# A change to a kernel

A Trainium2 kernel in raw Bass. Each change is traced through the code before it is run; then its result is given, and at the end why.

## The inputs

From the reference program:

~~~python
D_MODEL = 1024
BATCH = 1
SEQ = 1024
DEPTH = 1
N_META = 16
EPS = 1e-6
N_BRANCH = 4
POOL_WINDOWS = (2, 4, 8, 16)
POOL_GROUP = 64
POOL_W = POOL_GROUP * 4
MLA_HEADS = 8
QK_NOPE = 64
QK_ROPE = 32
V_DIM = 64
Q_RANK = 256
KV_RANK = 128
ROPE_THETA = 10000.0
MLA_W = MLA_HEADS * V_DIM
Q_BLOCK = 128
CONF_W = 256
CONF_K = 31
SC_W = 256
SC_K = 3
IN_SPLITS = (POOL_W, POOL_W,
             Q_RANK, KV_RANK, QK_ROPE, MLA_W,
             2 * CONF_W, CONF_W,
             3 * SC_W, SC_W,
             N_BRANCH * D_MODEL)
IN_W = sum(IN_SPLITS)
N_MEM = 256
D_MIX = D_MODEL
ML_HEADS = 4
ML_DH = D_MIX // 2 // ML_HEADS
ML_W = ML_HEADS * ML_DH
ML_CHUNK = 64
CONV_W = 4
FX_HEADS = 8
FX_DH = (D_MIX - ML_W) // FX_HEADS
FX_W = FX_HEADS * FX_DH
X_HEADS = 4
X_DH = D_MODEL // X_HEADS
D_FF = 4 * D_MODEL
IN_SIZES = (2 * ML_W, ML_W, ML_W, ML_HEADS, ML_HEADS, FX_W, FX_W, FX_W, FX_HEADS)
IN_COLS = 4 * ML_W + 2 * ML_HEADS + 3 * FX_W + FX_HEADS
def setup_inputs(seed=0):
    out = dict(first_inputs(seed))
    for name, value in second_inputs(seed + 1).items():
        if name != "x":
            out[name + "_2"] = value
    return out
def setup_inputs(seed=0):
    import zlib
    import numpy as np
    out = dict(_drawn_inputs(seed))
    spreads = {}
    factors = {'gate_bias': 8.0,
     'q_norm_g': 8.0,
     'kv_norm_g': 8.0,
     'conf_dw_b': 4.3,
     'conf_ln_g': 2.965,
     'conf_ln_b': 7.571,
     'ml_conv_b_2': 8.0,
     'ml_b_i_2': 64.0,
     'ml_b_f_2': 42.072,
     'fx_b_f_2': 34.928,
     'ln_x_2': 6.886,
     'ln_mem_2': 4.911}
    for name, (base, spread) in spreads.items():
        noise = np.random.default_rng([zlib.crc32(name.encode()), seed]).standard_normal(out[name].shape)
        drawn = base * np.exp(spread * noise) if base else spread * noise
        out[name] = __import__('jax').numpy.asarray(drawn.astype(out[name].dtype))
    for name, factor in factors.items():
        out[name] = (out[name] * factor).astype(out[name].dtype)
    return out
~~~

## The kernel

This version passes the check below. Parts that the changes do not touch are left out, as marked.

~~~python
from contextlib import ExitStack, contextmanager
import numpy as np
import concourse.bass as bass
from concourse import mybir
F32 = mybir.dt.float32
F32R = mybir.dt.float32r
ALU = mybir.AluOpType
ACT = mybir.ActivationFunctionType
AX = mybir.AxisListType
ds = bass.ds
P = 128
D = 1024
KT = D // P
S = 1024
ST = S // P
META = 16
L = META + S
HB = 512
# ... lines 19 to 43 left out
FIRST = {}
_n = 0
for _name, _it, _w in SEGMENTS:
    FIRST[_name] = _n
# ... lines 48 to 63 left out
class Steps:
    def __init__(self, order, banks, first):
        self.order, self.first = order, first
# ... lines 67 to 70 left out
        for st in range(16):
            self.cum.append(self.cum[-1] + self.chunks[st % ST])
        self.per = self.cum[16]
        self.bank = banks
        self.width = [-(-n // HB) for n in self.keys]
    def of(self, st):
        j = st % ST
        return st // ST, self.order[j], self.keys[j], self.blocks[j], self.chunks[j]
# ... lines 79 to 87 left out
TILES = (4, 5, 6, 7, 0, 1, 2, 3)
HALVES = {"w_o": 0, "ml_v": 2, "fx_v": 3, "w_out": 4, "w_xo": 6, "ffn": 8}
class Chain:
# ... lines 91 to 97 left out
    def loop(self, i, iterations, per):
        n0 = self.n
        self.base, self.n = i * per + n0, 0
        yield
        assert self.n == per, (self.n, per)
        self.base, self.n = 0, n0 + iterations * per
def block_kernel(nc, x_d, meta_d, units_d, vecs_d, grows_d, consts_d, rope_d, poolw_d, mem_d, out_d):
# ... lines 105 to 112 left out
    with ctx:
# ... lines 114 to 117 left out
        A_hi = sb("A_hi", [P, KT, L], F32R)
        A_lo = sb("A_lo", [P, KT, L], F32R)
# ... lines 120 to 126 left out
        stat = sb("stat", [P, 96])
# ... lines 128 to 223 left out
        x_q = ar("x_q", 16384, [P, 2, S])
        x_p = ar("x_p", 24576, [P, 4, 256])
        x_pT = ar("x_pT", 28672, [P, 2, S])
        x_vh = ar("x_vh", 36864, [P, 2, 256])
        x_o = ar("x_o", 38912, [P, KT, S])
# ... lines 229 to 239 left out
        ps = ctx.enter_context(nc.psum_tensor("ps", [P, 8, HB], F32))
        def pair(k):
            return ps[:, 2 * k:2 * k + 2, :]
        w_landed = [sem("w_landed0"), sem("w_landed1")]
        w_hi_ready, w_lo_ready, unit_done = sem("w_hi_ready"), sem("w_lo_ready"), sem("unit_done")
# ... lines 245 to 256 left out
        def asems(tag, more):
            return {k: sem(f"{tag}_{k}") for k in ("projA", "aux", "qk", "negmax", "p", "t", "pt", "pv", "o", "oT", "res",
# ... lines 259 to 266 left out
        sp_hi, sp_lo = sem("split_hi"), sem("split_lo")
# ... lines 268 to 271 left out
        sw = {k: sem(f"sweep_{k}") for k in ("ml_v", "fx_v", "w_out", "w_xo", "ffn")}
# ... lines 273 to 278 left out
        xa = {k: sem(f"xa_{k}") for k in ("k", "v", "q", "sc", "nm", "p", "pn", "t", "pt", "vh", "o", "out")}
# ... lines 280 to 326 left out
        def _(pe):
# ... lines 328 to 339 left out
            def unit(n, slot, k, meta_bank=None):
                pe.wait_ge(w_lo_ready, n + 1)
                outs = halves(k)
                if meta_bank is not None:
                    outs = outs + [(ps[:, meta_bank, 0:META], slice(0, META))]
                passes(outs, slot, 0, range(KT), P, A_hi, A_lo).then_inc(unit_done, 1)
# ... lines 346 to 376 left out
            def lead_out(name, n0, units, pairs=(0, 1), half=0):
                pe.wait_ge(s_norm["lo"], NORM_END[name])
                for u in range(units):
                    passes(halves(pairs[u])[half:half + 1], (n0 + u) % 2, 0, range(KT), P, A_hi, A_lo).then_inc(unit_done, 1)
# ... lines 381 to 428 left out
            passes([(ps[:, 5, 0:META], slice(0, META))], slot, 0, range(KT), P, A_hi, A_lo).then_inc(unit_done, 1)
# ... lines 430 to 440 left out
            def attention(i, s, steps, q, k, v_of, p, pT, rows, head_ready, turn_ready):
                first, per, cum = steps.first, steps.per, steps.cum
                def scores(st):
                    hh, qb, n, _, _ = steps.of(st)
# ... lines 445 to 455 left out
                def turn(st, cs):
# ... lines 457 to 459 left out
                    for c in cs:
                        g = cum[st] + c
                        if g >= 2:
                            pe.wait_ge(s["pt"], i * per + (g - 1))
# ... lines 464 to 471 left out
                def values(st):
                    hh, qb, _, nb, _ = steps.of(st)
                    pe.wait_ge(s["pt"], i * per + cum[st + 1])
# ... lines 475 to 501 left out
            with pe.Fori(0, 4) as i:
# ... lines 503 to 535 left out
                passes([(ps[:, 5, :], slice(META, META + HB)), (ps[:, 6, :], slice(META + HB, L))],
                       (n0 + 1) % 2, 0, range(KT), P, A_hi, A_lo).then_inc(unit_done, 1)
# ... lines 538 to 623 left out
            def sweep(name, split, hi, lo, off, evac, tiles=TILES, free=None):
                n0 = FIRST[name]
                for kp in range(4):
                    pe.wait_ge(sp_lo, SPLIT[split] + 2 * kp + 2)
                    sweep_unit(n0 + kp, (n0 + kp) % 2, kp, hi, lo, off, tiles=tiles, free=free)
                for kp in range(4):
                    sweep_unit(n0 + 4 + kp, (n0 + kp) % 2, kp, hi, lo, off,
                               free=lambda o: pe.wait_ge(evac, tiles.index(TILES[o]) + 1))
# ... lines 632 to 646 left out
            pe.wait_ge(sw["ml_v"], 4)
# ... lines 648 to 655 left out
            for u in range(2):
                pe.wait_ge(sw["ml_v"], 6 + 2 * u)
# ... lines 658 to 703 left out
            for kp in range(4):
                sweep_unit(n0 + kp, (n0 + kp) % 2, kp, A_hi, A_lo, META, tiles=range(ST),
                           free=lambda o: pe.wait_ge(ml["osig"], 4) if o == 4 else
                           pe.wait_ge(ml["out"], 5) if o == 6 else None)
            norm("lnmem", mem_t_[1], 2, (2, 3), lambda o: pe.wait_ge(sw["fx_v"], 2 * o + 6))
            n0 = FIRST["fx_heads"]
            with pe.Fori(0, 4) as i:
                n = i * 2 + n0
                s = s_fx
                unit(n, n0 % 2, 0)
                unit(n + 1, (n0 + 1) % 2, 1)
# ... lines 715 to 721 left out
                attention(i, s, FX_STEPS, fx_q, fx_k, lambda b, hh, r: fx_v[:, b, ds(i * P + hh * 64, 64)],
# ... lines 723 to 726 left out
            sweep("w_out", "mix", A_hi, A_lo, META, sw["w_out"])
            c0 = NORM["lnx"][0]
            def turned(i, o, e, read):
                pe.wait_ge(sw["w_out"], read)
# ... lines 731 to 734 left out
            pe.wait_ge(sw["w_out"], ST + 2)
            n0 = FIRST["x_k"]
            with pe.Fori(0, 2) as i:
                for u in range(4):
                    pe.wait_ge(w_lo_ready, i * 4 + (n0 + u + 1))
                    pe.wait_ge(xa["k"], i * 4 + (u + 1))
# ... lines 741 to 745 left out
            pe.wait_ge(sw["w_out"], 2 * ST)
            with pe.Fori(0, 2) as i:
                pe.wait_ge(xa["v"], i + 1)
                for kp in range(4):
                    sweep_unit(i * 4 + (n0 + kp), (n0 + kp) % 2, kp, mem_hi, mem_lo, 0, tiles=range(2), signal=False, bank=2)
                    if kp % 2:
                        turned(i, 4 + kp // 2, kp // 2, 2 * ST)
            pe.wait_ge(xa["v"], 3)
# ... lines 754 to 766 stand in the diff
                    for kt in range(2):
                        last = nc.tensor.matmul(ps[:, qb % 4, 0:256], x_q[:, kt, qb * P:(qb + 1) * P],
                                                x_kT[:, ds(i * 2 + kt, 1), :].rearrange("p a c -> p (a c)"),
                                                start=(kt == 0), stop=(kt == 1))
                    last.then_inc(xa["sc"], 1)
                for qb in range(3):
                    xscores(qb)
                for qb in range(ST):
# ... lines 775 to 795 stand in the diff
            def ffn_group(i, u0):
                n = i * 16 + n0
                for u in range(u0, 8):
                    if u0 == 0 and u < 4:
                        pe.wait_ge(sw["ffn"], i * 16 + (2 * u + 2))
                    if u >= 4:
                        pe.wait_ge(ff["relu"], i * 8 + (u - 3))
                    unit(n + u, (n0 + u) % 2, ffn_pair(u))
# ... lines 804 to 807 left out
                for kp in range(4):
                    sweep_unit(n + (12 + kp), (n0 + kp) % 2, kp, U_hi, U_lo, 0,
                               free=lambda o: pe.wait_ge(sw["ffn"], i * 16 + (8 + o + 1)))
            ffn_group(0, 2)
            with pe.Fori(1, 4) as i:
                ffn_group(i, 0)
        @block.scalar
        def _(act):
# ... lines 816 to 820 left out
            def settle():
                act.sem_inc(settled, 1)
            def after(n_first, i, per, u):
                n = n_first + u
                if isinstance(i, int):
                    n += i * per
                    if n + 2 < UNITS:
                        act.wait_ge(unit_done, n + 1)
                        feed(n + 2, n % 2, (n + 2) // 2)
                else:
                    act.wait_ge(unit_done, i * per + (n + 1))
                    feed(i * per + (n + 2), n % 2, i * (per // 2) + (n + 2) // 2)
            def bank_ready(half, o, unit):
                if o + 1 < ST:
                    act.wait_ge(bank_done, 7 * half + o + 1)
                else:
                    act.wait_ge(unit_done, unit + 1)
            def done(n_first, i, per, u):
                act.wait_ge(unit_done, i * per + (n_first + u + 1))
            class Norm:
                def __init__(self, name, src, xn_t, dst_hi, order, col, off, pairs=(0, 1), ready=None):
                    self.name, self.src, self.t, self.hi, self.order = name, src, xn_t, dst_hi, order
                    self.col, self.off, self.pairs, self.ready, self.next = col, off, pairs, ready, 0
                    j = GROWS.index(name)
                    act.dma_start(xn_t[0][:, :], grows_d[j:j + 1, :].to_broadcast([P, D])).then_inc(s_norm["g"], 16)
# ... lines 846 to 852 left out
                def run(self):
                    if self.next == 0:
                        self.stats()
                    for o, t in enumerate(self.order):
# ... lines 857 to 859 left out
                        fn(self.hi[:, :, self.off + t * P:self.off + (t + 1) * P],
                           pair(self.pairs[o % 2]).rearrange("p a (b c) -> p (a b) c", c=P), ACT.Copy).then_inc(s_norm["hi"], 1)
            act.dma_start(meta_x[0:META, :], meta_d).then_inc(meta_in, 16)
            act.dma_start(vecs[:, :], vecs_d).then_inc(consts_in, 16)
            act.dma_start(pre_t[0][:, :], grows_d[0:1, :].to_broadcast([P, D])).then_inc(s_norm["g"], 16)
# ... lines 865 to 873 left out
            chain(fn(pre_t[2][0:META, :], meta_x[0:META, :], ACT.Square, accum_out=stat[0:META, 16:17]))
            fn(stat[0:META, 17:18], stat[0:META, 16:17], ACT.Sqrt, scale=1.0 / D, bias=vec("eps", rows=slice(0, META)))\
                .then_inc(s_norm["std"], 1)
            for t in range(ST + 1):
                if t < ST:
                    act.wait_ge(x_in[t // 2], 16)
                    chain(fn(pre_t[2][:, :], X[:, t, :], ACT.Square, accum_out=stat[:, t:t + 1]))
                    fn(stat[:, 8 + t:9 + t], stat[:, t:t + 1], ACT.Sqrt, scale=1.0 / D, bias=vec("eps")).then_inc(s_norm["std"], 1)
                act.wait_ge(s_norm["tr"], t + 1)
                if t == 0:
                    fn(A_hi[:, :, 0:META], ps[:, 4, 0:KT * META].rearrange("p (a b) -> p a b", b=META), ACT.Copy)\
                        .then_inc(s_norm["hi"], 1)
                else:
                    fn(A_hi[:, :, META + (t - 1) * P:META + t * P], pair((t - 1) % 2).rearrange("p a (b c) -> p (a b) c", c=P),
# ... lines 888 to 890 left out
            for u in range(2):
                done(n0, 0, 4, u)
                fn(cq_raw[:, u, :], pair(2 + u), ACT.Identity).then_inc(in_evac, 1)
                after(n0, 0, 4, u)
# ... lines 895 to 898 left out
            chain(fn(ckv_raw[:, 0:META], ps[:, 4, 0:META], ACT.Identity))
            fn(ckv_raw[:, META:L], pair(0), ACT.Identity).then_inc(in_evac, 1)
            after(n0, 0, 4, 2)
# ... lines 902 to 905 left out
            act.wait_ge(st_col, 2)
            fn(stat[:, 40:48], ps[:, 5, 40:48], ACT.Sqrt, scale=1.0 / 128, bias=vec("eps")).then_inc(st_std, 1)
            fn(stat[0:META, 48:49], ps[0:META, 5, 48:49], ACT.Sqrt, scale=1.0 / 128, bias=vec("eps", rows=slice(0, META)))\
                .then_inc(st_std, 1)
            after(n0, 0, 4, 3)
            act.wait_ge(cq_f, 2)
            fn(ckv_hi[:, :], ckv_raw[:, :], ACT.Copy).then_inc(cq_h, 1)
# ... lines 913 to 924 stand in the diff
                        g = cum[st] + c
                        act.wait_ge(s["t"], i * per + (g + 1))
                        if st >= 2:
                            act.wait_ge(s["pv"], i * 16 + (st - 1))
                        lo_b, hi_b = 4 * c, min(4 * c + 4, nb)
                        if first and lo_b == 0:
                            chain(fn(pT[0:META, st % 2, 0, :], ps[0:META, 5 + g % 2, 0:P], ACT.Copy))
                            lo_b = 1
                        fn(pT[:, st % 2, lo_b:hi_b, :],
                           ps[:, 5 + g % 2, (lo_b % 4) * P:(lo_b % 4 + hi_b - lo_b) * P].rearrange("p (a b) -> p a b", b=P),
                           ACT.Copy).then_inc(s["pt"], 1)
# ... lines 936 to 942 left out
            act.sem_inc(s_mla["aux"], 1)
            with act.Fori(0, 4) as i, chain.loop(i, 4, 16 + 2):
# ... lines 945 to 959 left out
                after(n0, i, 2, 0)
# ... lines 961 to 963 left out
                after(n0, i, 2, 1)
                act.wait_ge(s["res"], i + 2)
                settle()
                fn(mla_hi[:, ds(i, 1), :].rearrange("p a c -> p (a c)"), mla_tmp[:, :], ACT.Copy).then_inc(s["hi"], 1)
            n0 = FIRST["conf_in"]
            for u in range(6):
                done(n0, 0, 6, u)
                if u < 2:
                    chain(fn(c_gate[:, u, 0:META], ps[:, 4 + u, 0:META], ACT.Sigmoid))
                    fn(c_gate[:, u, META:L], pair(u), ACT.Sigmoid).then_inc(in_evac, 1)
                if u == 4:
                    act.wait_ge(cz, 2)
                if u >= 4:
                    fn(sil_cg[:, u - 4, :], pair(u % 2), ACT.Silu).then_inc(in_evac, 1)
                after(n0, 0, 6, u)
            def gates(b, branch, after_first=None, before_last=None):
                n0 = FIRST[f"gates_{b}"]
                if b == "mla":
                    act.sem_inc(g_sig, 2)
# ... lines 983 to 1006 left out
            for u in range(8):
                done(n0, 0, 8, u)
                if u < 2:
                    chain(fn(sc_c[:, u, 0:META], ps[:, 4 + u, 0:META], ACT.Copy))
                    fn(sc_c[:, u, META:L], pair(u), ACT.Copy).then_inc(in_evac, 1)
                if u >= 6:
                    fn(sc_sil[:, u - 6, :], pair(u % 2), ACT.Silu).then_inc(in_evac, 1)
# ... lines 1014 to 1032 left out
            for t in range(2):
# ... lines 1034 to 1036 left out
                fn(pv[:, t, META:L], pair(t), ACT.Copy).then_inc(in_evac, 1)
                after(n0, 0, 4, t)
            for t in range(2):
                done(n0, 0, 4, 2 + t)
                fn(pool_sil[:, t, :], pair(t), ACT.Silu).then_inc(in_evac, 1)
# ... lines 1042 to 1048 left out
            def split_hi(src, ready, tiles=range(KT)):
                for k in tiles:
                    ready(k)
                    fn(A_hi[:, k, META:L], src[:, k, :], ACT.Copy).then_inc(sp_hi, 1)
# ... lines 1053 to 1058 left out
            act.dma_start(post_g[:, :], grows_d[1:2, :].to_broadcast([P, D])).then_inc(post_g_in, 16)
            n0 = FIRST["w_o"]
            ln1 = None
            for hb, tiles in enumerate((range(ST), TILES)):
# ... lines 1063 to 1068 left out
                for o, t in enumerate(tiles):
# ... lines 1070 to 1072 left out
                    fn(Y[:, t, hb * HB:(hb + 1) * HB], ps[:, t, :], ACT.Identity).then_inc(y_cp, 1)
# ... lines 1074 to 1084 left out
            act.sem_inc(r_f, 1)
# ... lines 1086 to 1091 left out
            act.sem_inc(r_ln, 1)
# ... lines 1093 to 1101 left out
            for o, t in enumerate(TILES):
                bank_ready(HALVES["ml_v"], o, n0 + 3)
                fn(ml_v[:, t, :, 0:P], ps[:, t, :].rearrange("p (a b) -> p a b", b=P), ACT.Identity).then_inc(sw["ml_v"], 1)
# ... lines 1105 to 1111 left out
            for u in range(2):
                done(n0, 0, 12, u)
                fn(qz[:, u, 3:3 + S], pair(u), ACT.Identity).then_inc(ml["z"], 1)
# ... lines 1115 to 1117 left out
            def ml_silu(i, u):
                act.wait_ge(ml["conv"], i * 2 + (u + 1))
                settle()
                fn(qk[:, u, :], conv[:, u, :], ACT.Silu, bias=vecs[:, ds(i + (VEC["ml_b"] + 4 * u), 1)]).then_inc(ml["qk"], 1)
            def next_z(i, u):
                done(n0, 0, 12, 3 * i - 1 + u)
                act.wait_ge(ml["conv"], i * 2 + (u - 1))
                fn(qz[:, u, 3:3 + S], pair(2), ACT.Identity).then_inc(ml["z"], 1)
# ... lines 1126 to 1128 left out
            def ml_head(i, last):
                act.dma_start(negm_bc[:, :], negm_d[ds(i, 1), :].to_broadcast([P, S])).then_inc(ml["negm"], 16)
# ... lines 1131 to 1163 left out
                fn(mix[:, i, :], pair(2), ACT.Sigmoid).then_inc(ml["osig"], 1)
# ... lines 1165 to 1168 left out
            def fx_values():
                for kp in range(3):
                    after(n0, 0, 4, kp)
                for t in range(ST):
                    bank_ready(HALVES["fx_v"], t, n0 + 3)
                    fn(fx_v[:, t, :], ps[:, t, :], ACT.Identity).then_inc(sw["fx_v"], 1)
# ... lines 1175 to 1184 left out
            with act.Fori(0, 4) as i, chain.loop(i, 4, 0):
                s = s_fx
                for hh in range(2):
                    act.dma_start(fx_q[96:97, hh, :], c_d[ds(i * 2 + hh, 1), :]).then_inc(s["aux"], 16)
                    act.dma_start(fx_k[64:65, hh, :], nc_d[ds(i * 2 + hh, 1), :]).then_inc(s["aux"], 16)
                for u in range(2):
                    act.wait_ge(unit_done, i * 2 + (n0 + u + 1))
                    fn(fx_q[0:64, u, :], ps[0:64, 2 * u:2 * u + 2, :], ACT.Identity).then_inc(s["projA"], 1)
                    fn(fx_k[0:64, u, :], ps[64:128, 2 * u:2 * u + 2, :], ACT.Identity).then_inc(s["projA"], 1)
                    after(n0, i, 2, u)
                attention(i, s, FX_STEPS, fx_p, fx_pT, 0.125)
                act.wait_ge(s["pv"], i * 16 + 16)
            split_hi(mix, lambda k: act.wait_ge(s_fx["res"], max(2, k - 2)))
# ... lines 1198 to 1200 left out
            for u in range(7):
                after(n0, 0, 8, u)
            act.dma_start(lnx_t[0][:, :], grows_d[GROWS.index("lnx"):GROWS.index("lnx") + 1, :].to_broadcast([P, D]))\
                .then_inc(s_norm["g"], 16)
            for o, t in enumerate(TILES):
                act.wait_ge(sw["w_out"], ST + o + 1)
                chain(fn(lnx_t[2][:, :], X[:, t, :], ACT.Square, accum_out=stat[:, 32 + t:33 + t]))
            fn(stat[:, 40:48], stat[:, 32:40], ACT.Sqrt, scale=1.0 / D, bias=vec("eps")).then_inc(s_norm["std"], 1)
            after(n0, 0, 8, 7)
            c0 = NORM["lnx"][0]
            def lnx_high(i, o, e):
                act.wait_ge(s_norm["tr"], i * 2 + (c0 + o + 1))
                settle()
                fn(A_hi[:, :, ds(i * (2 * P) + (META + o * P), P)],
                   pair((3, 0)[e]).rearrange("p a (b c) -> p (a b) c", c=P), ACT.Copy).then_inc(s_norm["hi"], 1)
            n0 = FIRST["x_k"]
            act.sem_inc(xa["k"], 2)
            act.sem_inc(xa["v"], 1)
            with act.Fori(0, 2) as i:
                for u in range(4):
                    act.wait_ge(unit_done, i * 4 + (n0 + u + 1))
                    settle()
                    fn(x_kT[:, ds(i * 4 + u, 1), :].rearrange("p a c -> p (a c)"), ps[:, 4 + u % 2, 0:256], ACT.Identity)\
                        .then_inc(xa["k"], 1)
                    after(n0, i, 4, u)
# ... lines 1226 to 1228 left out
            with act.Fori(0, 2) as i:
                for kp in range(4):
                    after(n0, i, 4, kp)
                    if kp == 3:
                        settle()
                        fn(x_v[:, :, ds(i * HB, HB)], ps[:, 2:4, :], ACT.Identity).then_inc(xa["v"], 1)
# ... lines 1235 to 1246 stand in the diff
                       accum_out=stat[:, 80 + qb:81 + qb]).then_inc(xa["p"], 1)
                def xcopy(qb):
                    act.wait_ge(xa["t"], i * 8 + (qb + 1))
                    fn(x_pT[:, :, qb * P:(qb + 1) * P], ps[:, 4 + qb % 2, 0:256].rearrange("p (a b) -> p a b", b=P),
                       ACT.Copy).then_inc(xa["pt"], 1)
                for qb in range(3):
                    xprob(qb)
                for qb in range(ST):
# ... lines 1255 to 1265 stand in the diff
            ln2 = Norm("ln2", lambda t: X[:, t, :], ln2_t, A_hi, TILES, 0, META, (0, 1),
                       ready=lambda o: act.wait_ge(sw["w_xo"], ST + o + 1))
            for o in range(6):
                ln2.stats()
            after(n0, 0, 8, 7)
            ln2.run()
            act.wait_ge(s_norm["lo"], NORM_END["ln2"])
            n0 = FIRST["ffn"]
            def ffn_group(i):
                for u in range(8):
# ... lines 1276 to 1278 left out
                    fn(relu[:, u % 2, :], pair(ffn_pair(u)), ACT.Relu).then_inc(ff["relu"], 1)
                    after(n0, i, 16, u)
                    act.wait_ge(ff["sq"], i * 8 + (u + 1))
                    fn(U_hi[:, u, :], relu2[:, :], ACT.Copy).then_inc(ff["hi"], 1)
                for u in range(8, 16):
                    after(n0, i, 16, u)
            with act.Fori(0, 3) as i:
                ffn_group(i)
            ffn_group(3)
            act.dma_start(lnf_t[0][:, :], grows_d[6:7, :].to_broadcast([P, D])).then_inc(lf_g, 16)
            for o, t in enumerate(TILES):
                act.wait_ge(sw["ffn"], 8 + 56 + o + 1)
                chain(fn(lnf_t[2][:, :], X[:, t, :], ACT.Square, accum_out=stat[:, t:t + 1]))
                fn(stat[:, 8 + t:9 + t], stat[:, t:t + 1], ACT.Sqrt, scale=1.0 / D, bias=vec("eps")).then_inc(lf_std, 1)
        @block.vector
        def _(dve):
            chain = Chain(dve, dve_chain)
            v = nc.vector
            class Norm:
                def __init__(self, name, src, xn_t, dst_hi, dst_lo, order, col, off, pairs=(0, 1)):
                    self.name, self.src, self.t, self.hi, self.lo = name, src, xn_t, dst_hi, dst_lo
                    self.order, self.col, self.off, self.pairs = order, col, off, pairs
                    self.c0, self.g0 = NORM[name]
                    self.next = 0
                def xn(self):
# ... lines 1304 to 1311 left out
                    v.scalar_tensor_tensor(self.t[1][:, o % 2, :], self.src(self.order[o]), stat[:, c:c + 1], self.t[0][:, :],
                                           ALU.mult, ALU.mult).then_inc(s_norm["xn"], 1)
                def low(self, o):
                    dve.wait_ge(s_norm["hi"], self.c0 + o + 1)
                    cols = slice(self.off + self.order[o] * P, self.off + (self.order[o] + 1) * P)
                    v.tensor_tensor(self.lo[:, :, cols], pair(self.pairs[o % 2]).rearrange("p a (b c) -> p (a b) c", c=P),
# ... lines 1318 to 1327 left out
            for t in range(-1, ST):
# ... lines 1329 to 1342 left out
                if t < 0:
                    v.tensor_tensor(A_lo[:, :, 0:META], ps[:, 4, 0:KT * META].rearrange("p (a b) -> p a b", b=META),
                                    A_hi[:, :, 0:META].bitcast(F32), ALU.subtract).then_inc(s_norm["lo"], 1)
                else:
                    cols = slice(META + t * P, META + (t + 1) * P)
                    v.tensor_tensor(A_lo[:, :, cols], pair(t % 2).rearrange("p a (b c) -> p (a b) c", c=P),
                                    A_hi[:, :, cols].bitcast(F32), ALU.subtract).then_inc(s_norm["lo"], 1)
# ... lines 1350 to 1355 left out
            id_b = ident.rearrange("p (a c) -> p a c", a=1).to_broadcast([P, ST, P])
            def diagonal(dst, c):
                return v.tensor_tensor(dst, id_b, stat[:, c:c + 8].rearrange("p (a b) -> p a b", b=1).to_broadcast([P, ST, P]),
# ... lines 1359 to 1363 left out
            bc = pair(1).rearrange("p a b -> p (a b)")
# ... lines 1365 to 1378 left out
            v.scalar_tensor_tensor(ckv_raw[:, META:L], ckv_raw[:, META:L], vec("kv_g"), pair(0).rearrange("p a b -> p (a b)"),
# ... lines 1380 to 1383 left out
            dve.sem_inc(kr_ready, 1)
            v.tensor_copy(mla_k[r64, 1, :], mla_k[r64, 0, :]).then_inc(kr_ready, 1)
            def attention(i, s, steps, scale, o_sb):
                def maximum(st):
                    scores = steps.scores(ps, st)
                    n = steps.of(st)[2]
                    dve.wait_ge(s["qk"], i * 16 + (st + 1))
                    chain(v.tensor_tensor(scores[:, n - P:n], scores[:, n - P:n], neg_future, ALU.add))
                    chain(v.tensor_reduce(stat[:, 64 + st:65 + st], scores, AX.X, ALU.max))
                    v.tensor_scalar(stat[:, 64 + st:65 + st], stat[:, 64 + st:65 + st], -scale, None, ALU.mult)\
                        .then_inc(s["negmax"], 1)
                def take(hh):
                    dve.wait_ge(s["p"], i * 16 + 8 * (hh + 1))
# ... lines 1397 to 1406 stand in the diff
                        take(0)
                take(1)
            n0 = FIRST["mla_heads"]
            dve.sem_inc(s_mla["res"], 1)
            dve.sem_inc(s_mla["out"], 1)
            with dve.Fori(0, 4) as i, chain.loop(i, 4, 4 + 32 + 2):
                s = s_mla
                for hh, (cnt, b0) in enumerate(((1, 3), (3, 0))):
                    dve.wait_ge(s["proj"], i * 4 + cnt)
                    if hh:
                        dve.wait_ge(s["projV"], i * 2 + 1)
                    rotary(mla_q[r64, hh, :], lambda r: ps[r, b0:b0 + 2, :], mla_rot, slice(META, L)).then_inc(s["projV"], 1)
# ... lines 1419 to 1422 left out
                v.tensor_tensor(mla_tmp[:, :], pair(0).rearrange("p a b -> p (a b)"), sil_mg[:, :], ALU.mult).then_inc(s["res"], 1)
                dve.wait_ge(s["hi"], i + 1)
                v.tensor_tensor(mla_lo[:, ds(i, 1), :].rearrange("p a c -> p (a c)"), mla_tmp[:, :],
                                mla_hi[:, ds(i, 1), :].bitcast(F32).rearrange("p a c -> p (a c)"), ALU.subtract).then_inc(s["out"], 1)
# ... lines 1427 to 1429 left out
            for t in range(2):
                dve.wait_ge(unit_done, n0 + 3 + t)
                chain(v.tensor_tensor(zc[:, t, 30:30 + META], ps[:, 4 + t, 0:META], c_gate[:, t, 0:META], ALU.mult))
                v.tensor_tensor(zc[:, t, 30 + META:30 + L], pair(t).rearrange("p a b -> p (a b)"), c_gate[:, t, META:L],
# ... lines 1434 to 1445 left out
            def gates(b, first, kind, before_last=None):
                n0 = FIRST[f"gates_{b}"]
                if first:
                    dve.sem_inc(g_mul, 2)
                sigs = (sig, sig_mla if b == "mla" else sig_b)
                def four_tiles(i):
                    for h in range(2):
# ... lines 1453 to 1455 left out
                        for e in range(2):
                            t = 2 * h + e
                            dve.wait_ge(g_sig, i * 4 + (GATED[b] + t + 3))
                            m_j = M[:, ds(i * 4 + t, 1), :].rearrange("p a c -> p (a c)")
# ... lines 1460 to 1480 left out
            dve.sem_inc(cln_f, 1)
# ... lines 1482 to 1501 left out
            for t in range(2):
                dve.wait_ge(unit_done, n0 + 5 + t)
                v.tensor_tensor(sc_y[:, t, :], pair(t).rearrange("p a b -> p (a b)"), sc_y[:, t, :], ALU.mult).then_inc(in_evac_v, 1)
            dve.wait_ge(in_evac_v, 4)
            for t in range(2):
                dve.wait_ge(cln_bc, 1)
                v.tensor_tensor(c_acc[:, t, :], c_acc[:, t, :], pair(3).rearrange("p a b -> p (a b)"), ALU.mult).then_inc(cln_n, 1)
# ... lines 1509 to 1531 left out
            dve.sem_inc(pl_p, 1)
# ... lines 1533 to 1539 left out
            dve.sem_inc(pl_p, 1)
# ... lines 1541 to 1550 left out
            def split_lo_tile(key, src, k):
                dve.wait_ge(sp_hi, SPLIT[key] + k + 1)
# ... lines 1553 to 1555 left out
            dve.sem_inc(g_mul, 1)
# ... lines 1557 to 1562 left out
            dve.sem_inc(y_sq, 1)
# ... lines 1564 to 1591 left out
            dve.sem_inc(r_f, 1)
            chain(v.tensor_scalar(rows["f"][hi64, :], ps[hi64, 0:2, :], vec("b_f", rows=hi64), None, ALU.add))
            dve.sem_inc(r_f, 1)
# ... lines 1595 to 1600 left out
            dve.sem_inc(r_u, 1)
# ... lines 1602 to 1607 left out
            dve.sem_inc(r_m, 1)
# ... lines 1609 to 1628 left out
            dve.sem_inc(ml["out"], 1)
            def ml_head(i, next_k):
# ... lines 1631 to 1636 left out
                for tb in range(2):
                    for sb_ in range(4 * tb + 4):
# ... lines 1639 to 1644 left out
                        v.scalar_tensor_tensor(ml_pT[:, sb_, c0 - tb * HB:HB], ps[:, 6 + step % 2, 0:w], float(P) ** -0.5,
                                               decay[:, step % 2, 0:w], ALU.mult, ALU.mult).then_inc(ml["pT"], 1)
                        if sb_ * P >= tb * HB and sb_ + 2 < ST:
# ... lines 1648 to 1658 left out
                chain(v.tensor_tensor(stat[:, 24:32].rearrange("p (a b) -> p a b", b=1), stat[:, 24:32].rearrange("p (a b) -> p a b", b=1),
                                      em_col[:, :, ds(i, 1)], ALU.max))
                chain(v.reciprocal(stat[:, 24:32], stat[:, 24:32]))
                v.tensor_tensor(ml_h[:, :, :].rearrange("p (a b) c -> p a b c", b=2), acc[:, :, :, 0:P],
                                stat[:, 24:32].rearrange("p (a b c) -> p a b c", a=4, b=2).to_broadcast([P, 4, 2, P]),
# ... lines 1664 to 1668 left out
                v.tensor_tensor(ml_h[:, :, :], ml_h[:, :, :],
                                stat[:, 8:16].rearrange("p (a b) -> p a b", b=1).to_broadcast([P, ST, P]), ALU.mult).then_inc(ml["h2"], 1)
                dve.wait_ge(ml["hT"], i + 1)
                dve.wait_ge(ml["osig"], i + 1)
                m_i = mix[:, ds(i, 1), :].rearrange("p a c -> p (a c)")
                chain(v.scalar_tensor_tensor(m_i, pair(3).rearrange("p a b -> p (a b)"), vecs[:, ds(i + VEC["ml_norm"], 1)], m_i,
                                             ALU.mult, ALU.mult))
                dve.sem_inc(ml["out"], 1)
            with dve.Fori(0, 3) as i, chain.loop(i, 3, 6 + 6):
# ... lines 1678 to 1680 left out
            for hh in range(2):
                chain(v.memset(fx_q[64:128, hh, :], 0.0))
                chain(v.memset(fx_q[64:65, hh, :], 1.0))
                chain(v.memset(fx_k[64:128, hh, :], 0.0))
                chain(v.memset(fx_k[96:97, hh, :], 1.0))
            dve.sem_inc(s_fx["res"], 1)
            dve.sem_inc(s_fx["out"], 1)
            Norm("lnmem", lambda t: mem_x[:, t, :], mem_t_, mem_hi, mem_lo, range(2), 0, 0, (2, 3)).run()
            with dve.Fori(0, 4) as i, chain.loop(i, 4, 32 + 2):
                s = s_fx
                attention(i, s, FX_STEPS, 0.125, fx_o)
                dve.wait_ge(s["oT"], i + 1)
# ... lines 1693 to 1701 stand in the diff
                        dve.wait_ge(unit_done, i * 16 + (last_unit + 1))
                    x_h = X[:, t, hb * HB:(hb + 1) * HB]
                    v.tensor_tensor(x_h, ps[:, t, :], x_h, ALU.add).then_inc(sw[key], 1)
                    if then is not None:
                        then(o)
            dve.wait_ge(x_moved, 48)
            for hb in range(2):
                residual("w_out", 0, hb, FIRST["w_out"] + 4 * hb + 3)
# ... lines 1710 to 1713 left out
            def lnx_tile(i, o, e):
                dve.wait_ge(s_norm["tr"], i * 2 + (c0 + o - 1))
                v.scalar_tensor_tensor(lnx_t[1][:, e, :], X[:, ds(i * 2 + o, 1), :].rearrange("p a c -> p (a c)"),
                                       stat[:, ds(i * 2 + (40 + o), 1)], lnx_t[0][:, :], ALU.mult, ALU.mult)\
                    .then_inc(s_norm["xn"], 1)
                dve.wait_ge(s_norm["hi"], i * 2 + (c0 + o + 1))
                cols = ds(i * (2 * P) + (META + o * P), P)
                v.tensor_tensor(A_lo[:, :, cols], pair((3, 0)[e]).rearrange("p a (b c) -> p (a b) c", c=P),
                                A_hi[:, :, cols].bitcast(F32), ALU.subtract).then_inc(s_norm["lo"], 1)
            for first in (0, 4):
# ... lines 1724 to 1730 stand in the diff
                    chain(v.tensor_reduce(stat[:, 64 + qb:65 + qb], ps[:, qb % 4, 0:256], AX.X, ALU.max))
                    v.tensor_scalar(stat[:, 64 + qb:65 + qb], stat[:, 64 + qb:65 + qb], -0.0625, None, ALU.mult)\
                        .then_inc(xa["nm"], 1)
                for qb in range(3):
                    xmax(qb)
                for qb in range(ST):
                    dve.wait_ge(xa["p"], i * 8 + (qb + 1))
                    chain(v.reciprocal(stat[:, 80 + qb:81 + qb], stat[:, 80 + qb:81 + qb]))
# ... lines 1739 to 1748 stand in the diff
            dve.wait_ge(s_norm["lo"], NORM_END["ln2"])
            dve.sem_inc(sw["ffn"], 8)
            dve.sem_inc(ff["lo"], 1)
            def ffn_group(i):
                for u in range(8):
                    dve.wait_ge(ff["lo"], i * 8 + (u + 1))
                    dve.wait_ge(ff["relu"], i * 8 + (u + 1))
# ... lines 1756 to 1758 left out
                residual("ffn", i, 0, n0 + 11)
                if isinstance(i, int) and i == 3:
                    residual("ffn", i, 1, n0 + 15, then=last_norm)
                else:
                    residual("ffn", i, 1, n0 + 15)
            def last_norm(o):
                for q in ((o - 2,) if 2 <= o < ST - 1 else (o - 2, o - 1, o) if o == ST - 1 else ()):
                    t = TILES[q]
# ... lines 1767 to 1774 left out
            with dve.Fori(0, 3) as i:
                ffn_group(i)
            ffn_group(3)
def _units(i):
# ... lines 1779 to 1797 left out
    def slabs(w, kp, c):
        return np.ascontiguousarray(w[256 * kp:256 * kp + 256, c:c + HB].reshape(2, P, HB).transpose(1, 0, 2)).reshape(P, 1024)
    def halves(w):
        for hb in range(2):
# ... lines 1802 to 1946 left out
~~~

## The check

Each version is built for the chip and then run in the instruction-level simulator with its race detector on. The run must end, and the outputs must be finite and agree with the reference within bounds. A version can fail by a data race, a semaphore race, a deadlock, NaN or inf, wrong values, a read of memory that it has not written, or a refusal by the build. The simulator fills memory that was never written with NaN and refuses most reads of bytes that still belong to an earlier tile.

## Change 1, to the kernel above

~~~diff
--- before.py
+++ after.py
@@ -754,13 +754,23 @@
             pe.wait_ge(xa["k"], 10)
             pe.wait_ge(s_norm["lo"], NORM_END["lnx"])
             n0 = FIRST["x_heads"]
-            with pe.Fori(0, 4) as i:
-                n = i * 2 + n0
-                unit(n, n0 % 2, 2)
-                pe.wait_ge(xa["out"], i * 2 + 1)
-                unit(n + 1, (n0 + 1) % 2, 3)
-                pe.wait_ge(xa["out"], i * 2 + 2)
+            def xvalues(i):
+                pe.wait_ge(xa["pt"], i * 8 + 8)
+                pe.wait_ge(xa["vh"], i + 1)
+                for dt in range(2):
+                    for hb in range(2):
+                        for mt in range(2):
+                            last = nc.tensor.matmul(ps[:, 6 - 2 * dt + hb, :], x_vh[:, mt, dt * P:(dt + 1) * P],
+                                                    x_pT[:, mt, hb * HB:(hb + 1) * HB], start=(mt == 0), stop=(mt == 1))
+                    last.then_inc(xa["o"], 1)
+            def xhead(i, first):
+                unit(i * 2 + n0, n0 % 2, 3)
+                if not first:
+                    pe.wait_ge(xa["pt"], i * 8)
+                unit(i * 2 + (n0 + 1), (n0 + 1) % 2, 2)
                 pe.wait_ge(xa["q"], i * 2 + 2)
+                if not first:
+                    xvalues(i - 1)
                 def xscores(qb):
                     if qb >= 4:
                         pe.wait_ge(xa["p"], i * 8 + (qb - 3))
@@ -775,21 +785,19 @@
                     if qb + 3 < ST:
                         xscores(qb + 3)
                     pe.wait_ge(xa["pn"], i * 8 + (qb + 1))
+                    if qb == 0 and not first:
+                        pe.wait_ge(xa["out"], i * 2)
                     if qb >= 2:
                         pe.wait_ge(xa["pt"], i * 8 + (qb - 1))
                     for mt in range(2):
                         last = nc.tensor.transpose(ps[:, 4 + qb % 2, mt * P:(mt + 1) * P], x_p[:, qb % 4, mt * P:(mt + 1) * P], ident)
                     last.then_inc(xa["t"], 1)
-                pe.wait_ge(xa["pt"], i * 8 + 8)
-                pe.wait_ge(xa["vh"], i + 1)
-                for dt in range(2):
-                    for hb in range(2):
-                        for mt in range(2):
-                            last = nc.tensor.matmul(ps[:, (6, 0)[dt] + hb, :], x_vh[:, mt, dt * P:(dt + 1) * P],
-                                                    x_pT[:, mt, hb * HB:(hb + 1) * HB], start=(mt == 0), stop=(mt == 1))
-                    last.then_inc(xa["o"], 1)
-            pe.wait_ge(xa["out"], 10)
-            sweep("w_xo", "xo", A_hi, A_lo, META, sw["w_xo"])
+            xhead(0, True)
+            with pe.Fori(1, 4) as i:
+                xhead(i, False)
+            xvalues(3)
+            sweep("w_xo", "xo", A_hi, A_lo, META, sw["w_xo"], range(ST),
+                  lambda o: pe.wait_ge(xa["out"], 8) if o == 4 else None)
             n0 = FIRST["ffn"]
             norm("ln2", ln2_t[1], ST, (0, 1), lambda o: pe.wait_ge(sw["w_xo"], ST + 2 * o + 6), lead_in(NORM["ln2"][0], n0, 2, (2, 3)))
             lead_out("ln2", n0, 2, (2, 3))
@@ -913,12 +921,13 @@
             def attention(i, s, steps, p, pT, scale):
                 first, per, cum = steps.first, steps.per, steps.cum
                 def probs(st):
-                    n = steps.of(st)[2]
+                    hh, qb, n = steps.of(st)[:3]
+                    total = 80 + 8 * hh + qb
                     act.wait_ge(s["negmax"], i * 16 + (st + 1))
                     if st >= 2:
                         act.wait_ge(s["t"], i * per + cum[st - 1])
                     fn(p[:, st % 2, 0:n], steps.scores(ps, st), ACT.Exp, bias=stat[:, 64 + st:65 + st], scale=scale,
-                       accum_out=stat[:, 80 + st:81 + st]).then_inc(s["p"], 1)
+                       accum_out=stat[:, total:total + 1]).then_inc(s["p"], 1)
                 def copies(st):
                     nb, chunks = steps.of(st)[3:]
                     for c in range(chunks):
@@ -1235,12 +1244,18 @@
                     if kp % 2:
                         lnx_high(i, 4 + kp // 2, kp // 2)
             n0 = FIRST["x_heads"]
-            act.sem_inc(xa["out"], 2)
-            with act.Fori(0, 4) as i:
+            def xout(i, dt):
+                act.wait_ge(xa["o"], i * 2 + (dt + 1))
+                settle()
+                fn(x_o[:, ds(i * 2 + dt, 1), :].rearrange("p a c -> p (a c)"), pair(3 - dt), ACT.Identity).then_inc(xa["out"], 1)
+            def xhead(i, first):
                 for u in range(2):
                     act.wait_ge(unit_done, i * 2 + (n0 + u + 1))
-                    fn(x_q[:, u, :], pair(2 + u), ACT.Identity).then_inc(xa["q"], 1)
-                    after(n0, i, 2, u)
+                    fn(x_q[:, u, :], pair(3 - u), ACT.Identity).then_inc(xa["q"], 1)
+                    after(n0 + u, i, 2, 0)
+                if not first:
+                    xout(i - 1, 0)
+                    xout(i - 1, 1)
                 def xprob(qb):
                     act.wait_ge(xa["nm"], i * 8 + (qb + 1))
                     fn(x_p[:, qb % 4, :], ps[:, qb % 4, 0:256], ACT.Exp, bias=stat[:, 64 + qb:65 + qb], scale=0.0625,
@@ -1255,11 +1270,13 @@
                     xcopy(qb)
                     if qb + 3 < ST:
                         xprob(qb + 3)
-                for dt in range(2):
-                    act.wait_ge(xa["o"], i * 2 + (dt + 1))
-                    settle()
-                    fn(x_o[:, ds(i * 2 + dt, 1), :].rearrange("p a c -> p (a c)"), pair((3, 0)[dt]), ACT.Identity).then_inc(xa["out"], 1)
-            split_hi(x_o, lambda k: act.wait_ge(xa["out"], 2 + k + 1))
+            xhead(0, True)
+            with act.Fori(1, 4) as i:
+                xhead(i, False)
+            split_hi(x_o, lambda k: act.wait_ge(xa["out"], 6), range(4))
+            xout(3, 0)
+            xout(3, 1)
+            split_hi(x_o, lambda k: act.wait_ge(xa["out"], max(6, k + 1)), range(4, KT))
             n0 = FIRST["w_xo"]
             for u in range(7):
                 after(n0, 0, 8, u)
@@ -1397,10 +1414,9 @@
                     dve.wait_ge(s["pv"], i * 16 + 8 * (hh + 1))
                     c = 80 + 8 * hh
                     chain(v.reciprocal(stat[:, c:c + 8], stat[:, c:c + 8]))
-                    for j, qb in enumerate(steps.order):
-                        last = v.tensor_scalar(o_sb[:, qb, hh * 64:(hh + 1) * 64], ps[:, 7, qb * 64:(qb + 1) * 64],
-                                               stat[:, c + j:c + j + 1], None, ALU.mult)
-                    last.then_inc(s["o"], 1)
+                    v.tensor_tensor(o_sb[:, :, hh * 64:(hh + 1) * 64], ps[:, 7, :].rearrange("p (a b) -> p a b", b=64),
+                                    stat[:, c:c + 8].rearrange("p (a b) -> p a b", b=1).to_broadcast([P, ST, 64]),
+                                    ALU.mult).then_inc(s["o"], 1)
                 for st in range(16):
                     maximum(st)
                     if st == 10:
@@ -1693,9 +1709,9 @@
                 v.tensor_copy(mix[:, ds(i + 4, 1), :].rearrange("p a c -> p (a c)"), ps[:, 5:7, :].rearrange("p a b -> p (a b)"))\
                     .then_inc(s["res"], 1)
             split_lo("mix", mix)
-            def residual(key, i, hb, last_unit, then=None):
+            def residual(key, i, hb, last_unit, then=None, tiles=TILES):
                 half = HALVES[key] + hb
-                for o, t in enumerate(TILES):
+                for o, t in enumerate(tiles):
                     if o + 1 < ST:
                         dve.wait_ge(bank_done, i * 14 + (7 * half + o + 1))
                     else:
@@ -1724,7 +1740,9 @@
                 with dve.Fori(0, 2) as i:
                     for e in range(2):
                         lnx_tile(i, first + e, e)
-            with dve.Fori(0, 4) as i, chain.loop(i, 4, 16):
+            def xhead(i, first):
+                if not first:
+                    dve.wait_ge(xa["o"], i * 2)
                 v.tensor_copy(x_vh[:, :, :], x_v[:, :, ds(i * 256, 256)]).then_inc(xa["vh"], 1)
                 def xmax(qb):
                     dve.wait_ge(xa["sc"], i * 8 + (qb + 1))
@@ -1739,10 +1757,12 @@
                     v.tensor_scalar(x_p[:, qb % 4, :], x_p[:, qb % 4, :], stat[:, 80 + qb:81 + qb], None, ALU.mult).then_inc(xa["pn"], 1)
                     if qb + 3 < ST:
                         xmax(qb + 3)
-                dve.wait_ge(xa["o"], i * 2 + 2)
+            xhead(0, True)
+            with dve.Fori(1, 4) as i, chain.loop(i - 1, 3, 16):
+                xhead(i, False)
             split_lo("xo", x_o)
             ln2 = Norm("ln2", lambda t: X[:, t, :], ln2_t, A_hi, A_lo, TILES, 0, META)
-            residual("w_xo", 0, 0, FIRST["w_xo"] + 3)
+            residual("w_xo", 0, 0, FIRST["w_xo"] + 3, tiles=range(ST))
             residual("w_xo", 0, 1, FIRST["w_xo"] + 7, then=lambda o: ln2.xn() if o in (4, 6) else None)
             ln2.run()
             n0 = FIRST["ffn"]
~~~

### Trace

1. Hunks in order.
 - PE x_heads: units move to pair 3 then pair 2. Head i-1's value products move into head i (banks 6,7 and 4,5). The first head is peeled. An `out` wait is added at `qb == 0`. The w_xo sweep gets `range(ST)` and a `free` lambda.
 - ACT attention: the accumulator column becomes `80 + 8*hh + qb`.
 - ACT x_heads: pair order, `xout(i - 1, ...)` and a peeled head; `sem_inc(xa["out"], 2)` is removed; `split_hi` runs in two halves.
 - DVE attention: eight scalings become one broadcast multiply.
 - DVE `residual` gets `tiles`; the x loop is peeled and its `o` wait moves to the top; the w_xo first half uses `range(ST)`.

2. Does head 0 find its banks free? The first unit writes 6,7, last used by the lnx turns with pair 3. PE has passed `s_norm["lo"] >= NORM_END["lnx"]`, and DVE's subtraction is the last reader. The second unit writes 4,5, last used by x_k. `xa["k"] >= 10` is 2 preset plus 8 copies, so all are read. Banks 2,3 from x_v are covered by `xa["v"] >= 3`. All free.

3. Banks 6,7 in heads 1 to 3. Head 1's unit overwrites head 0's projection, which PE knew was read at `q >= 2`. Head 2's unit overwrites the values of head 0, read by `xout(0, 0)`; PE waited `out >= 2` at `qb == 0` of head 1. Head 3 likewise had `out >= 4` in head 2. Inside head i, `xvalues(i - 1)` writes 6,7 after `q >= 2i + 2`, when both copies to x_q have completed.

4. Banks 4,5. Head i-1's transposes end there, and the second unit waits `pt >= 8i`, which is all copies. Values with dt=1 use `6 - 2 + hb` = 4,5, after the same `q` wait. ACT reads `pair(3 - 1)` = 4,5 and raises `out` to 2i. The first transpose of head i waits for exactly 2i, and qb=1 follows on the same queue. Does a transpose in head 0 lack a guard? It needs only `q >= 2`, which is present.

5. Banks 0 to 3. Scores 0 to 2 of head i overwrite banks last read by `xprob(4..6)` of head i-1, and score 3 the one read by `xprob(7)`. PE's last `pn` wait there is 8i; DVE increments `pn` after waiting `p`, so both ACT and DVE have read them. The value products no longer touch these banks, so nothing else needs guarding.

6. SBUF buffers across the overlap.
 - x_q: ACT writes head i after `unit_done` of a unit issued behind head i-1's scores; the Trainium skill, TensorE page, says matmuls start and complete in program order. Covered.
 - x_pT: `xvalues(i - 1)` reads it while head i begins. ACT's `xcopy(0)` follows `xout(i - 1, 1)`, which waited `o >= 2i`. Covered.
 - x_vh: DVE rewrites it after `dve.wait_ge(xa["o"], i * 2)`. PE needs `vh >= i`, given by DVE's head i-1. Covered.
 - x_p: slots 0 to 2 of head i need head i-1's transposes; ACT waited `t` up to 8i in `xcopy(7)`. Covered.
 - stat 64.. and 80..: DVE waited `p` to 8i before rewriting maxima, and ACT's `t` wait implies `pn`, which follows DVE's use of the sums.

7. Is there a cycle? Head 1: PE unit, `pt >= 8` (ACT finished head 0), unit, `q >= 4` from ACT copies that wait for `unit_done`. Then `xvalues(0)` with `vh >= 1` gives `o = 2`; ACT's xouts give `out = 2`; DVE copies x_vh and takes scores. PE reaches `pn >= 9` and then `out >= 2`. Each supplier stands ahead of its consumer. Head 3 is the same with 24, 8, 6. Afterwards `xvalues(3)` waits `pt >= 32` and `vh >= 4`, both supplied. The weight feeds: `after(n0 + u, i, 2, 0)` gives n = n0+u, the same wait and slot as `after(n0, i, 2, u)`; for the peeled head it is plain integers.

8. Chain counts. DVE head 0 adds 8 reduces and 8 reciprocals, 16. The loop then takes `chain.loop(i - 1, 3, 16)`: base (i-1)*16 + n0, where n0 already holds head 0, and the end is n0 + 48. The total is 64 as before, and the in-loop assertion sees 16. ACT's head uses no chain.

9. Split of x_o. Tiles 0 to 3 wait `out >= 6`, reached through `xout(2, 1)` in head 3; tiles 4,5 wait 6; tile 6 waits 7; tile 7 waits 8. Tile k is written at increment k+1, so each is complete. May A_hi be overwritten while a unit reads it? ACT passed `unit_done` for head 3's second unit, and `xvalues(3)` reads neither A buffer. DVE's A_lo writes wait `sp_hi`, which follows that. The sequence `sp_hi` 17 to 24 keeps k order.

10. Sweep w_xo. Positional arguments land on `tiles` and `free`. Banks 0 to 3 are free by step 5, and the o=4 call waits `out >= 8`, so banks 4 to 7 have been read by both xouts. The second half begins with tile 4: `range(8).index(4) + 1` = 5. DVE's first-half residual now goes 0..7, so the fifth increment is tile 4; tile 0 waits for 1. The `bank_done` order matches `range(ST)` on both sides. The second half stays on TILES, as ACT's and PE's ln2 waits expect. The body of `sweep_unit` is left out, but the fx_v caller uses the same `tiles` and `free` form.

11. Attention columns. For hh=0 the sums go to 80..87, for hh=1 to 88..95, within `[P, 96]`. `order` supplies each qb, and all eight are complete at `p >= 8(hh+1)`. The old loop paired order position j with qb; now column c+qb pairs with block qb directly, and the broadcast view `(a b)` with b=1 matches `ps[:, 7, :]` as eight blocks of 64. One input is PSUM and one SBUF: legal for VectorE, whose page in the Trainium skill's PSUM text permits one PSUM tensor input. The reciprocal is chained before the read, closing the same-engine hazard. Does a permuted column get rewritten too early? hh=0 columns are rewritten only in the next trip, after its negmax, which DVE issues after both takes. Reaching `o` once per take leaves its count unchanged.

12. Removed preset of `out` by 2: every printed wait was rebased (2i, 8, 6, k+1). The old `out >= 10` is gone. No stale threshold appears.

13. No fault was found. The riskiest access is the transpose of head i into bank 4 after `xvalues(i - 1)` used it, closed by `pe.wait_ge(xa["out"], i * 2)`. Next is the w_xo sweep into banks 4 to 7, closed by `out >= 8`. The forecast is a version that passes; residual doubt lies in the omitted helper bodies.

Verdict before the run: it passes the check (chance of passing: 90 in 100).

### Result

The version passed the check.

## Why change 1 passed

A near version failed with a data race:

~~~text
PsumBankConflict: PSUM bank conflict (core 0): PE WRITE(ps) and the earlier Activation READ(ps) both use PSUM bank 4, partitions 0-31, and nothing orders them: the earlier instruction is Activation instruction #989 and engine PE is only synchronized with Activation instructions through #988.
Prior Instruction I-12207 : ACT Activation wait:S[xa_t]>=7 out=[dt.float32@x_pT_137_set+768:[[2048, 128], [1024, 2], [1, 128]]] in=[dt.float32@ps_set+2048:[[4096, 128], [1, 256]], 0, 1, 0] func=ActivationFunctionType.Copy  update:S[xa_pt]++1
[cut]
~~~

From that version to this one (the hunks that bear on the fault; 3 others are left out):

~~~diff
--- before.py
+++ after.py
@@ -761,12 +761,12 @@
                     for hb in range(2):
                         for mt in range(2):
-                            last = nc.tensor.matmul(ps[:, 4 + 2 * dt + hb, :], x_vh[:, mt, dt * P:(dt + 1) * P],
+                            last = nc.tensor.matmul(ps[:, 6 - 2 * dt + hb, :], x_vh[:, mt, dt * P:(dt + 1) * P],
                                                     x_pT[:, mt, hb * HB:(hb + 1) * HB], start=(mt == 0), stop=(mt == 1))
                     last.then_inc(xa["o"], 1)
             def xhead(i, first):
-                unit(i * 2 + n0, n0 % 2, 2)
+                unit(i * 2 + n0, n0 % 2, 3)
                 if not first:
-                    pe.wait_ge(xa["out"], i * 2 - 2)
-                unit(i * 2 + (n0 + 1), (n0 + 1) % 2, 3)
+                    pe.wait_ge(xa["pt"], i * 8)
+                unit(i * 2 + (n0 + 1), (n0 + 1) % 2, 2)
                 pe.wait_ge(xa["q"], i * 2 + 2)
                 if not first:
@@ -787,5 +787,5 @@
                     pe.wait_ge(xa["pn"], i * 8 + (qb + 1))
                     if qb == 0 and not first:
-                        pe.wait_ge(xa["out"], i * 2 - 1)
+                        pe.wait_ge(xa["out"], i * 2)
                     if qb >= 2:
                         pe.wait_ge(xa["pt"], i * 8 + (qb - 1))
@@ -1248,9 +1248,9 @@
                 act.wait_ge(xa["o"], i * 2 + (dt + 1))
                 settle()
-                fn(x_o[:, ds(i * 2 + dt, 1), :].rearrange("p a c -> p (a c)"), pair(2 + dt), ACT.Identity).then_inc(xa["out"], 1)
+                fn(x_o[:, ds(i * 2 + dt, 1), :].rearrange("p a c -> p (a c)"), pair(3 - dt), ACT.Identity).then_inc(xa["out"], 1)
             def xhead(i, first):
                 for u in range(2):
                     act.wait_ge(unit_done, i * 2 + (n0 + u + 1))
-                    fn(x_q[:, u, :], pair(2 + u), ACT.Identity).then_inc(xa["q"], 1)
+                    fn(x_q[:, u, :], pair(3 - u), ACT.Identity).then_inc(xa["q"], 1)
                     after(n0 + u, i, 2, 0)
                 if not first:
~~~

The riskiest place is the start of head i on PE, where a projection unit lands while ACT may still be copying the last transposes of head i-1 out of banks 4 and 5. At `qb` 7, PE has waited only for `xa["pt"]` >= 8(i-1)+6. The copies for qb 6 (bank 4) and qb 7 (bank 5) are therefore still open.

The passing version sends the first unit to pair 3 (banks 6, 7). It then executes `pe.wait_ge(xa["pt"], i * 8)` before the second unit enters pair 2.

The near version ran `unit(i * 2 + n0, n0 % 2, 2)` first, with no new `pt` wait. Its `pt` wait in `xvalues(i - 1)` came after both units. Its message matches: the ACT read waits `xa_t` >= 7 and writes `x_pT` at +768 = 6·128, so it is `xcopy(6)`. It reads `ps` at +2048 = 4·512, bank 4, and PE was synchronized only through #988, not #989. The PE write is unnamed, but the wait for 7 places the read in head 0, and the next bank 4 write on PE's queue is head 1's first unit.

With the swapped pairs, `xout(i - 1, 1)` reads banks 4 and 5. `pe.wait_ge(xa["out"], i * 2)` at `qb == 0` holds the next transposes back until that read is complete.

The deciding order comes from the code and the message. The Trainium skill's PSUM page also says that two engines on one bank and quadrant at once collide.

The trace in hindsight. The forecast was right. Step 4 decided it: `pt >= 8i` before the second unit, and `out` at 2i before the first transpose. Step 3 closes banks 6 and 7, where the first unit now lands ahead of that `pt` wait: `q >= 2` for head 1, `out >= 2` for head 2, `out >= 4` for head 3.



Step 10 rested on the left-out body of `sweep_unit`, inferred from the printed `fx_v` caller. The pass settles, for the simulator, the doubt about omitted helper bodies in steps 10 and 13. It shows nothing about a chip. Step 13 ranked the transpose into bank 4 as riskiest. The near run shows the earlier projection into bank 4 to be the more exposed access, and step 4 had closed that one too.

To carry over. When a loop's tail work is moved into the next trip, list the last reads of each PSUM bank in the old trip and check that a wait for the final one stands before the first new write to that bank; a two-deep ring's own waits leave its last two reads open.
